# A change to a kernel

A Trainium2 kernel in raw Bass. Each change is traced through the code before it is run; then its result is given, and at the end why.

## The inputs

From the reference program:

~~~python
D_MODEL = 2048
BATCH = 1
SEQ = 256
DEPTH = 2
CHUNK = 64
EPS = 1e-6
NEG_INF = -1e30
RET_HEADS = 8
RET_DK = D_MODEL // 16
RET_DV = D_MODEL // 16
RET_QK = RET_HEADS * RET_DK
RET_WIDTH = RET_HEADS * RET_DV
ROPE_BASE = 10000.0
POOL_WIDTH = D_MODEL - RET_WIDTH
POOL_WINDOWS = (2, 4, 8, 16)
POOL_GROUPS = len(POOL_WINDOWS)
POOL_GROUP_DIM = POOL_WIDTH // POOL_GROUPS
ATTN_HEADS = 32
KV_HEADS = 4
HEAD_DIM = D_MODEL // ATTN_HEADS
WINDOW = 128
WINDOW_CHUNKS = WINDOW // CHUNK
D_FF = 4 * D_MODEL
EVEN_IN = 2 * RET_QK + 2 * RET_WIDTH + POOL_WIDTH
ODD_IN = (ATTN_HEADS + 2 * KV_HEADS) * HEAD_DIM
N_EVEN = (DEPTH + 1) // 2
N_ODD = DEPTH // 2
kernel_name = "hybrid_retention_pool_swa_trunk"
_drawn_inputs = setup_inputs
def setup_inputs(seed: int = 0) -> dict:
    key = jax.random.key(seed)
    ks = jax.random.split(key, 16)
    f32 = jnp.float32
    nrm = lambda k, shape, scale: (jax.random.normal(k, shape, f32) * scale)
    return {
        "x": nrm(ks[0], (BATCH, SEQ, D_MODEL), 1.0),
        "mix_norm": 1.0 + nrm(ks[1], (DEPTH, D_MODEL), 0.05),
        "mlp_norm": 1.0 + nrm(ks[2], (DEPTH, D_MODEL), 0.05),
        "w1": nrm(ks[3], (DEPTH, D_MODEL, D_FF), D_MODEL ** -0.5),
        "w2": nrm(ks[4], (DEPTH, D_FF, D_MODEL), D_FF ** -0.5),
        "rp_w_in": nrm(ks[5], (N_EVEN, D_MODEL, EVEN_IN), D_MODEL ** -0.5),
        "pool_w": nrm(ks[6], (N_EVEN, POOL_GROUPS, POOL_GROUP_DIM, POOL_GROUP_DIM), POOL_GROUP_DIM ** -0.5),
        "pool_scale": 1.0 + nrm(ks[7], (N_EVEN, POOL_WIDTH), 0.1),
        "rp_w_out": nrm(ks[8], (N_EVEN, D_MODEL, D_MODEL), D_MODEL ** -0.5),
        "attn_w_qkv": nrm(ks[9], (N_ODD, D_MODEL, ODD_IN), D_MODEL ** -0.5),
        "attn_b_qkv": nrm(ks[10], (N_ODD, ODD_IN), 0.02),
        "attn_sinks": nrm(ks[11], (N_ODD, ATTN_HEADS), 0.5),
        "attn_w_o": nrm(ks[12], (N_ODD, D_MODEL, D_MODEL), D_MODEL ** -0.5),
        "attn_b_o": nrm(ks[13], (N_ODD, D_MODEL), 0.02),
        "final_norm": 1.0 + nrm(ks[14], (D_MODEL,), 0.05),
    }
def setup_inputs(seed=0):
    import zlib
    import numpy as np
    out = dict(_drawn_inputs(seed))
    spreads = {}
    factors = {'attn_b_qkv': 5.333, 'attn_sinks': 8.0, 'attn_b_o': 4.639}
    for name, (base, spread) in spreads.items():
        noise = np.random.default_rng([zlib.crc32(name.encode()), seed]).standard_normal(out[name].shape)
        drawn = base * np.exp(spread * noise) if base else spread * noise
        out[name] = __import__('jax').numpy.asarray(drawn.astype(out[name].dtype))
    for name, factor in factors.items():
        out[name] = (out[name] * factor).astype(out[name].dtype)
    return out
~~~

## The kernel

This version passes the check below. Parts that the changes do not touch are left out, as marked.

~~~python
from contextlib import ExitStack
import numpy as np
import concourse.bass as bass
from concourse import mybir
F32 = mybir.dt.float32
F32R = mybir.dt.float32r
ACT = mybir.ActivationFunctionType
ALU = mybir.AluOpType
AX_X = mybir.AxisListType.X
P = 128
D = 2048
S = 256
EPS = 1e-6
NEG_INF = -1e30
TT = S // P
KT = D // P
COLS = 512
SLABS = 8
SK = KT // SLABS
RING = 4
G4 = D // COLS
CHUNK = 64
HEADS, DK = 8, 128
POOL_WINDOWS = (2, 4, 8, 16)
PG = 256
TAIL = POOL_WINDOWS[-1]
KV, HD = 4, 64
D_FF = 4 * D
N_IN = 10
N_OUT = N_IN
N_MLP0 = N_OUT + G4
N_QKV = N_MLP0 + 2 * D_FF // COLS
N_WO = N_QKV + 5
N_MLP1 = N_WO + G4
N_END = N_MLP1 + 2 * D_FF // COLS
IN_COLS = [0, 1024, 2048, 512, 1536, 2560, 4096, 4608, 3072, 3584]
IN_POSTS = [1, 2, 2, 3, 4, 4, 4, 4, 5, 6]
def posts(n):
    if isinstance(n, int) and n < N_IN:
        return IN_POSTS[n]
    return n - 3
T_IN, H_IN = 8, 8
T_OUT, H_OUT = T_IN + 20, H_IN + 6
# ... lines 44 to 48 left out
def build_program(nc, x, gains, w1, w2, w_in, pool_w, pool_gain, w_out, w_qkv, b_qkv, sink_cols, w_o, b_o,
                  final_gain, ident_c, rotary_c, decay_c, window_c, out):
    with ExitStack() as ctx:
        def sb(name, shape, dt=F32):
            return ctx.enter_context(nc.sbuf_tensor(name, shape, dt))
        def sem(name):
            return ctx.enter_context(nc.semaphore(name))
# ... lines 56 to 58 left out
        xs = sb("xs", [P, TT, D])
        a_hi = sb("a_hi", [P, KT, S], F32R)
        a_lo = sb("a_lo", [P, KT, S], F32R)
        b_hi = sb("b_hi", [P, KT, S], F32R)
        b_lo = sb("b_lo", [P, KT, S], F32R)
# ... lines 64 to 66 left out
        ident = sb("ident", [P, P])
        gain = sb("gain", [P, 4, KT])
        pool_g = sb("pool_g", [P, 8])
        sinks = sb("sinks", [P, 4 * KV])
        sumsq = sb("sumsq", [P, 5, TT * G4])
        meansq = sb("meansq", [P, 5, TT])
        rms = sb("rms", [P, 5, TT])
        rstd = sb("rstd", [P, 5, TT])
        stat = sb("stat", [P, 4, 8])
        soft = sb("soft", [P, 2, 4, 4])
        scratch = sb("scratch", [P, 12352])
        off = [0]
        def part(*shape):
            n = int(np.prod(shape))
            v = scratch[:, off[0]:off[0] + n]
            off[0] += n
            if len(shape) == 2:
                v = v.rearrange("p (a b) -> p a b", a=shape[0])
            if len(shape) == 3:
                v = v.rearrange("p (a b c) -> p a b c", a=shape[0], b=shape[1])
            return v
# ... lines 88 to 90 left out
        decay = part(HEADS, S)
        window = part(4, 2 * P + TAIL)
        pool_m = part(4, 2, PG)
        trig = part(TT, 2, DK // 2)
        r_p = part(2, S + P)
        diffT = part(4, S)
        rot = part(TT, 4, DK // 2)
        off[0] = 0
        bias = part(2560)
        bo = part(D)
        a_kT = part(KV, 3, P)
        v_pad = part(3 * KV, 3 * HD)
        a_qT = part(2 * 4, P)
        e_buf = part(2 * 4, P + 1)
        probT = part(2 * 4, P)
        fin_gain = bias[:, 0:D]
        acc = ctx.enter_context(nc.psum_tensor("acc", [P, 4 * COLS], F32))
        tb = [ctx.enter_context(nc.psum_tensor(f"tb{i}", [P, COLS], F32)) for i in range(2)]
# ... lines 109 to 114 stand in the diff
        hi_done = sem("hi_done")
        lo_done = sem("lo_done")
        slab_done = sem("slab_done")
        evac_done = sem("evac_done")
        post_done = sem("post_done")
        t_full = sem("t_full")
        t_free = sem("t_free")
        op_hi = sem("op_hi")
        aux_full = sem("aux_full")
        aux_free = sem("aux_free")
        sumsq_done = sem("sumsq_done")
        mean_done = sem("mean_done")
        rms_done = sem("rms_done")
        rstd_done = sem("rstd_done")
        p_done = sem("p_done")
        p_used = sem("p_used")
        o_out = sem("o_out")
        o_centred = sem("o_centred")
        o_square = sem("o_square")
        o_var = sem("o_var")
        o_std = sem("o_std")
        e_in = sem("e_in")
# ... lines 137 to 143 stand in the diff
            return acc[:, bass.ds((n % 2) * (2 * COLS) + t * COLS, COLS)] if not isinstance(n, int) \
                else acc[:, (n % 2) * 2 * COLS + t * COLS:(n % 2) * 2 * COLS + (t + 1) * COLS]
        def cols(t, start, size):
            return t[:, :, start:start + size] if isinstance(start, int) else t[:, :, bass.ds(start, size)]
        def rows(t, start, size):
# ... lines 149 to 159 stand in the diff
                    rr = slice(r, r + SK * P) if isinstance(r, int) else bass.ds(r, SK * P)
                    cc = slice(col, col + COLS) if isinstance(col, int) else bass.ds(col, COLS)
                    sp.dma_start(raw[:, s, :, :],
                                 w[rr, cc].rearrange("(k p) c -> p k c", p=P)).then_inc(raw_in[s], 16)
            for n in range(N_IN):
# ... lines 165 to 167 left out
            def mlp(layer, n0):
                with sp.Fori(0, 4) as q:
                    with sp.Fori(0, G4) as g:
                        load(q * 8 + g + n0, w1[layer], 0, q * D + g * COLS)
                    with sp.Fori(0, G4) as g:
                        load(q * 8 + g + (n0 + 4), w2[layer], q * D, g * COLS)
            mlp(0, N_MLP0)
            load(N_QKV, w_qkv, 0, D)
            for g in range(G4):
                load(g + (N_QKV + 1), w_qkv, 0, g * COLS)
# ... lines 178 to 194 stand in the diff
            pool.wait_ge(mixer_in, 32)
            pool.wait_ge(rstd_done, 3)
            pool.wait_ge(t_free, T_QKV + 2)
            for t in range(TT):
                last = pool.tensor_tensor(xs[:, t, :], xs[:, t, :], bo, ALU.add)
            last.then_inc(bo_added, 1)
            pool.wait_ge(post_done, posts(N_WO - 1))
            pool.dma_start(fin_gain, final_gain.partition_broadcast(P)).then_inc(final_in, 16)
        @block.tensor
        def _(pe):
            def group(n, x_hi, x_lo, after, before={}):
                for s in range(SLABS):
                    if s in before:
                        before[s]()
                    if s == 0 and (not isinstance(n, int) or n >= 2):
                        pe.wait_ge(evac_done, n - 1)
                    pe.wait_ge(lo_done, SLABS * n + s + 1)
                    for k in range(SK):
                        kt = s * SK + k
                        for t in range(TT):
# ... lines 215 to 218 left out
                            mm = pe.matmul(acc_of(n, t), x_lo[:, kt, tok], hi, start=False, stop=(kt == KT - 1))
                    mm.then_inc(slab_done, 1)
                    if s in after:
                        after[s]()
            def transposes(T, src, ready, value):
                pe.wait_ge(ready, value)
                if not isinstance(T, int) or T > 0:
                    pe.wait_ge(t_free, T)
                for k in range(4):
                    for t in range(TT):
                        c = (k % 2) * S + t * P
                        mm = pe.transpose(tb[k // 2][:, c:c + P], src(k, t), ident[:])
                    if k % 2:
                        mm.then_inc(t_full, 1)
            def z_tile(k, t):
                return z[:, t, k * P:(k + 1) * P]
            def zr_tile(k, t):
# ... lines 236 to 245 stand in the diff
            def scores(h2, U, kq_ready):
                pe.wait_ge(t_free, kq_ready)
                if U:
# ... lines 249 to 254 left out
            def values(h2, Hd):
                for i in range(2):
# ... lines 257 to 262 left out
                    mm = pe.matmul(o[1], r_p[:, i, S:S + P], v[1], start=False, stop=True)
                    if h < 3:
                        mm.then_inc(p_used, 1)
# ... lines 266 to 277 left out
            def pooling(n, T, U):
                def differences():
                    pe.wait_ge(evac_done, n)
                    if U:
                        pe.wait_ge(aux_free, U)
                    for c in range(4):
# ... lines 284 to 288 left out
                        mm = pe.matmul(d[:, P:P + TAIL], z0, window[:, g, 2 * P:2 * P + TAIL],
                                       start=False, stop=True, skip_group_check=True)
                        if c % 2:
                            mm.then_inc(aux_full, 1)
                def mapped():
                    pe.wait_ge(aux_free, U + 2)
                    pe.wait_ge(t_free, T)
                    for a in range(2):
                        g = 2 * (n - 7) + a
                        for d in range(2):
                            for c in range(2):
                                mm = pe.matmul(tb[a][:, d * S:(d + 1) * S], pool_m[:, g, c, d * P:(d + 1) * P],
# ... lines 301 to 307 stand in the diff
                elif n in (3, 6):
                    after = retention(n, T, U, Hd)
                    T, U, Hd = T + 2, U + 4, Hd + 4
# ... lines 311 to 321 stand in the diff
            def wide(n0, x_hi, x_lo, T, n_ops):
                with pe.Fori(0, G4 - 1) as i:
                    group(i + (n0 + 1), x_hi, x_lo, z_post(i + (n0 + 1), i * 2 + T) if n_ops else {})
            group(N_OUT, b_hi, b_lo, z_post(N_OUT, T), need(T + 2))
            wide(N_OUT, b_hi, b_lo, T_OUT, 2)
            def mlp(n0, T0):
# ... lines 328 to 338 left out
                n1, T2 = n0 + 24, T1 + 24
# ... lines 340 to 342 left out
            n1, T = mlp(N_MLP0, T_OUT + 6)
# ... lines 344 to 347 left out
            def attention(n, g, T, U):
                def scores(two):
                    pe.wait_ge(aux_free, U + 2 * two)
                    for side in range(2):
                        rows_ = slice(side * HD, (side + 1) * HD)
                        for a in range(2):
                            for c in range(2):
# ... lines 355 to 357 left out
                                mm = pe.matmul(aux[side][:, o:o + P], a_qT[rows_, 4 * a + chunk, :],
                                               a_kT[rows_, g, win, :], start=True, stop=True)
                        mm.then_inc(aux_full, 1)
                def probs(two):
                    T1 = T + 2 + 3 * two
                    pe.wait_ge(t_free, T1)
                    for side in range(2):
                        pe.wait_ge(e_prob, U + 2 * two + side + 1 - U_ATT)
                        for i in range(4):
                            mm = pe.transpose(tb[side][:, i * P:(i + 1) * P], e_buf[:, 4 * side + i, 0:P], ident[:])
                        mm.then_inc(t_full, 1)
                def values(two):
                    T1 = T + 4 + 3 * two
                    pe.wait_ge(t_free, T1)
                    for c in range(2):
                        chunk = 2 * two + c
                        win = (0, 0, 1, 2)[chunk]
                        o = tb[0].rearrange("p (k t) -> p k t", k=4)[:, :, c * CHUNK:(c + 1) * CHUNK]
                        for side in range(2):
                            v = v_pad[:, win * KV + g, (1 - side) * HD:(1 - side) * HD + P]
                            pr = probT[:, 4 * side:4 * side + 4, :].rearrange("p (a c) r -> p a c r", c=2)[:, :, c, :]
                            mm = pe.matmul(o, v, pr, start=(side == 0), stop=(side == 1))
                    mm.then_inc(t_full, 1)
                def run(*steps):
                    return lambda: [f(i) for f, i in steps]
                def queries():
                    transposes(T, z_tile, post_done, posts(n - 1))
# ... lines 385 to 401 stand in the diff
            wide(n1, b_hi, b_lo, T, 0)
        @block.scalar
        def _(act):
            def group(n, after):
                for s in range(SLABS):
                    act.wait_ge(raw_in[s], (n + 1) * 16)
                    if not isinstance(n, int) or n > 0 or s >= RING:
                        act.wait_ge(slab_done, SLABS * n + (s + 1 - RING))
                    act.copy(w_hi[:, s % RING, :, :], raw[:, s, :, :]).then_inc(hi_done, 1)
                    if s in after:
                        for f in after[s]:
                            f()
            def evac(n, func=ACT.Copy, norm=None):
                def run():
                    act.wait_ge(slab_done, SLABS * n)
                    if norm is not None:
                        act.wait_ge(rstd_done, norm + 1)
                    if not isinstance(n, int) or n >= 2:
                        act.wait_ge(post_done, posts(n - 2))
                    for t in range(TT):
                        s = 1.0 if norm is None else rstd[:, norm, t:t + 1]
                        last = act.activation(z[:, t, :], acc_of(n - 1, t), func, scale=s)
                    last.then_inc(evac_done, 1)
                return run
            def split(T, H, hi, kt, scales=None, halves=2):
                def run():
                    for b in range(halves):
# ... lines 429 to 431 left out
                        else:
                            for k in range(2):
                                last = act.activation(rows(hi, kt + 2 * b + k, 1), tb[b][:, k * S:(k + 1) * S]
                                                      .rearrange("p (k t) -> p k t", k=1), ACT.Identity,
                                                      scale=scales(2 * b + k))
                        last.then_inc(op_hi, 1)
                return run
            def squares(norm, g, src, ready, value):
                def run():
                    for t in range(TT):
                        act.drain()
                        if t == 0:
                            act.wait_ge(ready, value)
                        s = t * G4 + g
                        s = sumsq[:, norm, s:s + 1] if isinstance(s, int) else sumsq[:, norm, bass.ds(s, 1)]
                        last = act.activation(junk[:], src(t), ACT.Square, accum_out=s)
                    act.drain().then_inc(sumsq_done, 1)
                return run
            def root(norm):
                def run():
                    act.wait_ge(mean_done, norm + 1)
                    act.activation(rms[:, norm, :], meansq[:, norm, :], ACT.Sqrt).then_inc(rms_done, 1)
                return run
            def gain_of(layer, g):
                def one(k):
# ... lines 457 to 465 stand in the diff
                    for b in range(2):
                        act.wait_ge(t_full, T + b + 1)
                        act.copy(dst[:, 2 * b:2 * b + 2, :], tb[b].rearrange("p (k t) -> p k t", k=2)) \
                           .then_inc(t_free, 1)
                return run
            def results(T, half):
                def run():
                    act.wait_ge(t_full, T + 2)
                    for t in range(TT):
                        act.copy(r_o[:, t, half * COLS:(half + 1) * COLS], tb[t][:]).then_inc(t_free, 1)
                    act.drain().then_inc(o_out, 1)
                return run
            def deviations(half):
                def run():
                    act.wait_ge(o_centred, half + 1)
                    for t in range(TT):
                        last = act.activation(diffT[:, 2 * t:2 * t + 2, :].rearrange("p a b -> p (a b)"),
                                              r_o[:, t, half * COLS:(half + 1) * COLS], ACT.Square)
                    last.then_inc(o_square, 1)
                return run
            def o_root(half):
                def run():
                    act.wait_ge(o_var, half + 1)
                    act.activation(stat[:, 2, :], stat[:, 1, :], ACT.Sqrt).then_inc(o_std, 1)
                return run
            def differences(U):
                def run():
                    for b in range(2):
                        act.wait_ge(aux_full, U + b + 1)
                        act.copy(diffT[:, 2 * b:2 * b + 2, :], aux[b].rearrange("p (k t) -> p k t", k=2)) \
                           .then_inc(aux_free, 1)
                return run
            U = 0
# ... lines 499 to 510 stand in the diff
                elif n in (3, 6):
                    after = {2: [evac(n, ACT.Identity, 0)], 7: [results(T, n // 6)]}
                    T, U = T + 2, U + 4
                elif n in (7, 8):
                    after = {2: [evac(n, ACT.Identity, 0)], 4: [differences(U)],
# ... lines 516 to 519 left out
                    T, H, U = T + 2, H + 2, U + 2
# ... lines 521 to 566 left out
            def keys(T):
                def run():
                    for b in range(2):
                        act.wait_ge(t_full, T + b + 1)
                        src = tb[b].rearrange("p (g t) -> p g t", g=2)
                        dst = a_kT[:, 2 * b:2 * b + 2, :, :]
                        act.copy(dst[:, :, 0, :], src[:, :, 0:P])
                        act.copy(dst[:, :, 2, :], src[:, :, P:S])
                        act.copy(dst[:, :, 1, 0:CHUNK], src[:, :, 2 * CHUNK:3 * CHUNK])
                        act.copy(dst[:, :, 1, CHUNK:P], src[:, :, CHUNK:2 * CHUNK])
                        act.drain().then_inc(t_free, 1)
# ... lines 578 to 580 left out
            U = 0
            def attention(n, g, T, H, U):
                def queries():
                    for b in range(2):
                        act.wait_ge(t_full, T + b + 1)
                        act.mul(a_qT[:, 4 * b:4 * b + 4, :].rearrange("p c (k q) -> p k c q", k=2),
                                tb[b].rearrange("p (k c q) -> p k c q", k=2, c=4), HD ** -0.5).then_inc(t_free, 1)
                def exps(two):
                    for side in range(2):
                        act.wait_ge(e_in, U + 2 * two + side + 1)
                        e = e_buf[:, 4 * side:4 * side + 4, :]
                        act.activation(e, e, ACT.Exp).then_inc(e_exp, 1)
                def probs(two):
                    for side in range(2):
                        act.wait_ge(t_full, T + 2 + 3 * two + side + 1)
                        act.copy(probT[:, 4 * side:4 * side + 4, :], tb[side].rearrange("p (k t) -> p k t", k=4)) \
                           .then_inc(t_free, 1)
                def result(two):
# ... lines 599 to 611 stand in the diff
            with act.Fori(0, 3) as i:
                n = i + (n1 + 1)
                group(n, {2: [evac(n)], 3: [squares(4, i, lambda t: z[:, t, :], post_done, posts(n - 1))]})
# ... lines 615 to 620 stand in the diff
                for s in range(SLABS):
                    dve.wait_ge(hi_done, SLABS * n + (s + 1))
                    dve.tensor_tensor(w_lo[:, s % RING, :, :], raw[:, s, :, :],
                                      w_hi[:, s % RING, :, :].bitcast(F32), ALU.subtract).then_inc(lo_done, 1)
                    if s in after:
                        for f in after[s]:
                            f()
            def split(H, hi, lo, kt, scales=None):
                def run():
                    for b in range(2):
                        dve.wait_ge(op_hi, H + b + 1)
                        if scales is None:
                            last = dve.tensor_tensor(rows(lo, kt + 2 * b, 2), tb[b].rearrange("p (k t) -> p k t", k=2),
                                                     rows(hi, kt + 2 * b, 2).bitcast(F32), ALU.subtract)
                        else:
                            for k in range(2):
                                last = dve.scalar_tensor_tensor(
# ... lines 638 to 641 left out
                        last.then_inc(t_free, 1)
                return run
            def gain_of(layer, g):
                def one(k):
                    c = g * 4 + k
                    return gain[:, layer, c:c + 1] if isinstance(c, int) else gain[:, layer, bass.ds(c, 1)]
                return one
            def mean(norm):
                def run():
                    dve.wait_ge(sumsq_done, G4 * (norm + 1))
                    dve.tensor_reduce(meansq[:, norm, :], sumsq[:, norm, :].rearrange("p (t g) -> p t g", g=G4),
                                      AX_X, ALU.add)
                    dve.drain()
                    dve.tensor_scalar(meansq[:, norm, :], meansq[:, norm, :], 1.0 / D, EPS, ALU.mult, ALU.add) \
                       .then_inc(mean_done, 1)
                return run
            def inverse(norm):
                def run():
# ... lines 660 to 668 stand in the diff
                    dve.wait_ge(evac_done, n)
                    half = DK // 2
                    src = [z[:].rearrange("p t (h d) -> p t h d", h=4)[:, :, :, i * half:(i + 1) * half] for i in (0, 1)]
                    dst = [zr[:].rearrange("p t (h d) -> p t h d", h=4)[:, :, :, i * half:(i + 1) * half] for i in (0, 1)]
# ... lines 673 to 682 left out
                    dve.drain().then_inc(post_done, 1)
# ... lines 684 to 702 left out
                def run():
                    o = heads_of(half)
                    dve.wait_ge(o_out, half + 1)
                    dve.tensor_reduce(per_head(0), o, AX_X, ALU.add)
                    dve.drain()
                    dve.tensor_scalar(stat[:, 0, :], stat[:, 0, :], 1.0 / DK, None, ALU.mult)
                    dve.drain()
                    dve.tensor_tensor(o, o, per_head(0).unsqueeze(3).broadcast_to([P, TT, 4, DK]), ALU.subtract) \
                       .then_inc(o_centred, 1)
                return run
            def variance(half):
                def run():
                    dve.wait_ge(o_square, half + 1)
                    sq = diffT.rearrange("p (t a) (h d) -> p t a h d", t=TT, h=2)
                    dve.tensor_reduce(stat[:, 1, :], diffT.rearrange("p a (h d) -> p (a h) d", h=2), AX_X, ALU.add)
                    dve.drain()
                    dve.tensor_scalar(stat[:, 1, :], stat[:, 1, :], 1.0 / DK, EPS, ALU.mult, ALU.add) \
                       .then_inc(o_var, 1)
                return run
            def scale(half):
                def run():
                    o = heads_of(half)
                    dve.wait_ge(o_std, half + 1)
                    dve.reciprocal(stat[:, 3, :], stat[:, 2, :])
                    dve.drain()
                    dve.tensor_tensor(o, o, per_head(3).unsqueeze(3).broadcast_to([P, TT, 4, DK]), ALU.mult)
                return run
            def gate(n, half):
                def run():
                    dve.wait_ge(evac_done, n)
                    dve.drain()
                    dve.tensor_tensor(z[:], z[:], r_o[:, :, half * COLS:(half + 1) * COLS], ALU.mult) \
                       .then_inc(post_done, 1)
                return run
            U = 0
# ... lines 738 to 746 stand in the diff
                        after[7] = [scale(0)]
                elif n in (3, 6):
                    after = {3: [decays(n // 6, 0, U)], 5: [decays(n // 6, 1, U + 2)]}
                    U += 4
# ... lines 751 to 763 left out
            def x_add(n, g, keep):
                def run():
                    dve.wait_ge(evac_done, n)
                    xg = cols(xs, g * COLS, COLS)
                    add = dve.tensor_tensor(xg, xg, z[:], ALU.add)
                    if not keep:
                        add.then_inc(post_done, 1)
                        return
                    dve.drain()
                    dve.tensor_copy(z[:], xg).then_inc(post_done, 1)
                return run
# ... lines 775 to 820 left out
            def keys_values():
                dve.wait_ge(evac_done, N_QKV + 1)
# ... lines 823 to 830 left out
                for win, t, lo, hi in ((0, 0, 0, P), (2, 1, 0, P), (1, 1, 0, CHUNK), (1, 0, CHUNK, P)):
                    v = z[lo:hi, t, 256:512].rearrange("p (g d) -> p g d", g=KV)
                    last = dve.tensor_tensor(v_pad[lo:hi, win * KV:(win + 1) * KV, HD:2 * HD], v, vb[lo:hi], ALU.add)
                dve.drain().then_inc(post_done, 1)
            group(N_QKV + 1, {2: [keys_values]})
            def attention(n, g, H, U):
                def queries():
                    dve.wait_ge(evac_done, n)
                    b = bias[:, g * COLS:(g + 1) * COLS].unsqueeze(1).broadcast_to([P, TT, COLS])
                    dve.tensor_tensor(z[:], z[:], b, ALU.add).then_inc(post_done, 1)
                def softmax(two):
                    for side in range(2):
                        u = U + 2 * two + side
                        s4 = aux[side].rearrange("p (k l) -> p k l", k=4)
                        e = e_buf[:, 4 * side:4 * side + 4, :]
                        sink = sinks[:, 4 * g + 2 * side:4 * g + 2 * side + 2].unsqueeze(2).broadcast_to([P, 2, 2])
                        top, m = soft[:, side, 0, :], soft[:, side, 1, :]
                        m22 = m.rearrange("p (a c) -> p a c", a=2)
                        dve.wait_ge(aux_full, 12 + u + 1)
                        if two == 0:
                            dve.memset(s4.rearrange("p (a c) l -> p a c l", c=2)[:, :, 0, CHUNK:P], NEG_INF)
# ... lines 852 to 856 left out
                        dve.tensor_tensor(e[:, :, P:P + 1].rearrange("p (a c) l -> p a (c l)", a=2), sink, m22, ALU.subtract)
                        dve.tensor_tensor(e[:, :, 0:P], s4, m.unsqueeze(2).broadcast_to([P, 4, P]), ALU.subtract) \
                           .then_inc(aux_free, 1)
                        dve.drain().then_inc(e_in, 1)
                    for side in range(2):
                        u = U + 2 * two + side
                        e = e_buf[:, 4 * side:4 * side + 4, :]
                        total, inv = soft[:, side, 2, :], soft[:, side, 3, :]
                        dve.wait_ge(e_exp, u + 1)
                        dve.tensor_reduce(total, e, AX_X, ALU.add)
                        dve.drain()
                        dve.reciprocal(inv, total)
                        dve.drain()
                        dve.tensor_tensor(e[:, :, 0:P], e[:, :, 0:P], inv.unsqueeze(2).broadcast_to([P, 4, P]),
                                          ALU.mult).then_inc(e_prob, 1)
                def result(two):
                    dve.wait_ge(op_hi, H + two + 1)
# ... lines 874 to 900 stand in the diff
    ang = np.arange(S, dtype=np.float32)[:, None] * inv_freq[None, :]
    t = np.stack([np.cos(ang), np.sin(ang)], axis=1)
    return np.ascontiguousarray(t.reshape(TT, P, 2, half).transpose(1, 0, 2, 3).astype(np.float32))
def decay_table():
# ... lines 905 to 907 left out
    later = g ** (P + i - j)
# ... lines 909 to 926 left out
    gains = np.ascontiguousarray(norms.reshape(4, KT, P).transpose(2, 0, 1))
# ... lines 928 to 945 left out
~~~

## The check

Each version is built for the chip and then run in the instruction-level simulator with its race detector on. The run must end, and the outputs must be finite and agree with the reference within bounds. A version can fail by a data race, a semaphore race, a deadlock, NaN or inf, wrong values, a read of memory that it has not written, or a refusal by the build. The simulator fills memory that was never written with NaN and refuses most reads of bytes that still belong to an earlier tile.

## Change 1, to the kernel above

~~~diff
--- before.py
+++ after.py
@@ -109,6 +109,7 @@
         aux = [ctx.enter_context(nc.psum_tensor(f"aux{i}", [P, COLS], F32)) for i in range(2)]
         raw_in = [sem(f"raw_in{i}") for i in range(SLABS)]
         x_in = [sem(f"x_in{i}") for i in range(G4)]
+        first_in = sem("first_in")
         const_in = sem("const_in")
         mixer_in = sem("mixer_in")
         final_in = sem("final_in")
@@ -137,7 +138,8 @@
         e_exp = sem("e_exp")
         e_prob = sem("e_prob")
         bo_added = sem("bo_added")
-        out_ready = sem("out_ready")
+        out_ready0 = sem("out_ready0")
+        out_ready1 = sem("out_ready1")
         out_sent = sem("out_sent")
         block = ctx.enter_context(nc.Block())
         def acc_of(n, t):
@@ -149,11 +151,11 @@
             return t[:, start:start + size, :] if isinstance(start, int) else t[:, bass.ds(start, size), :]
         @block.sync
         def _(sp):
-            for g in range(G4):
-                sp.dma_start(xs[:, :, g * COLS:(g + 1) * COLS],
-                             x[:, g * COLS:(g + 1) * COLS].rearrange("(t p) c -> p t c", p=P)).then_inc(x_in[g], 16)
             def load(n, w, row, col, turn=0):
                 for s in range(SLABS):
+                    if isinstance(n, int) and n == 0 and s % 2 == 0:
+                        c = slice(s // 2 * COLS, (s // 2 + 1) * COLS)
+                        sp.dma_start(xs[:, :, c], x[:, c].rearrange("(t p) c -> p t c", p=P)).then_inc(x_in[s // 2], 16)
                     if not isinstance(n, int) or n >= 1:
                         sp.wait_ge(lo_done, SLABS * (n - 1) + s + 1)
                     r = row + (s + turn) % SLABS * SK * P
@@ -178,17 +180,18 @@
             for g in range(G4):
                 load(g + N_WO, w_o, 0, g * COLS)
             mlp(1, N_MLP1)
-            for t in range(TT):
-                sp.wait_ge(out_ready, t + 1)
-                sp.dma_start(out[t * P:(t + 1) * P, :], xs[:, t, :]).then_inc(out_sent, 16)
-            sp.wait_ge(out_sent, 16 * TT)
+            for h in range(2):
+                c = slice(h * (D // 2), (h + 1) * (D // 2))
+                for t, ready in enumerate((out_ready0, out_ready1)):
+                    sp.wait_ge(ready, h + 1)
+                    sp.dma_start(out[t * P:(t + 1) * P, c], xs[:, t, c]).then_inc(out_sent, 16)
+            sp.wait_ge(out_sent, 16 * 4)
         @block.gpsimd
         def _(pool):
-            for dst, src in ((ident[:], ident_c), (gain[:], gains), (trig, rotary_c), (decay, decay_c),
+            for dst, src in ((trig, rotary_c), (decay, decay_c),
                              (window, window_c), (pool_g[:], pool_gain), (sinks[:], sink_cols)):
                 pool.dma_start(dst, src).then_inc(const_in, 16)
-            pool.dma_start(pool_m, pool_w.rearrange("g (c p) d -> p g c d", p=P)
-                           .rearrange("p g c d -> p g c d")).then_inc(const_in, 16)
+            pool.dma_start(pool_m, pool_w.rearrange("g (c p) d -> p g c d", p=P)).then_inc(const_in, 16)
             pool.wait_ge(slab_done, SLABS * (N_OUT + 1))
             pool.dma_start(bias, b_qkv.partition_broadcast(P)).then_inc(mixer_in, 16)
             pool.dma_start(bo, b_o.partition_broadcast(P)).then_inc(mixer_in, 16)
@@ -236,10 +239,14 @@
                 return zr[:, t, k * P:(k + 1) * P]
             def z_post(n, T):
                 return {1: lambda: transposes(T, z_tile, post_done, posts(n - 1))}
-            pe.wait_ge(const_in, 16 * 8)
-            for j in range(G4):
-                transposes(2 * j, lambda k, t: xs[:, t, (4 * j + k) * P:(4 * j + k + 1) * P], x_in[j], 16)
-            pe.wait_ge(t_free, T_IN)
+            def x_quarter(j):
+                return lambda: transposes(2 * j, lambda k, t: xs[:, t, (4 * j + k) * P:(4 * j + k + 1) * P], x_in[j], 16)
+            def x_split(j):
+                return lambda: pe.wait_ge(t_free, 2 * j + 2)
+            pe.wait_ge(first_in, 32)
+            x_quarter(0)()
+            group(0, a_hi, a_lo, {2 * j - 2: x_quarter(j) for j in range(1, G4)}, {2 * j: x_split(j) for j in range(G4)})
+            pe.wait_ge(const_in, 16 * 6)
             T, U, Hd = T_IN, 0, 0
             def rot_post(n, T):
                 return {2: lambda: transposes(T, zr_tile, post_done, posts(n - 1))}
@@ -301,7 +308,7 @@
                                                diffT[:, 2 * a + c, :], start=(c == 0), stop=(c == 1))
                         mm.then_inc(t_full, 1)
                 return {1: differences, 3: mapped}
-            for n in range(N_IN):
+            for n in range(1, N_IN):
                 if n in (1, 2, 4, 5):
                     after = rot_post(n, T)
                     T += 2
@@ -311,11 +318,9 @@
                 elif n in (7, 8):
                     after = pooling(n, T, U)
                     T, U = T + 2, U + 2
-                elif n == 9:
+                else:
                     after = z_post(n, T)
                     T += 2
-                else:
-                    after = {}
                 group(n, a_hi, a_lo, after)
             def need(T):
                 return {6: lambda: pe.wait_ge(t_free, T)}
@@ -385,17 +390,24 @@
                 def scores0():
                     pe.wait_ge(t_free, T + 2)
                     scores(0)
-                return {1: queries, 2: scores0, 3: run((probs, 0), (scores, 1)), 4: run((values, 0)),
-                        5: run((probs, 1), (values, 1))}
+                if n == N_WO:
+                    return {1: [queries], 2: [scores0], 3: [run((scores, 1))], 4: [run((probs, 0))],
+                            5: [run((values, 0), (probs, 1), (values, 1))]}, {}
+                return {1: [queries], 2: [scores0], 4: [run((scores, 1))], 6: [run((probs, 0))], 7: [run((values, 0))]}, \
+                    {0: [run((probs, 1))], 1: [run((values, 1))]}
             group(N_QKV + 1, a_hi, a_lo, {2: lambda: transposes(T, zr_tile, post_done, posts(N_QKV))})
             T += 2
             U = U_ATT = 12
+            late = {}
             for g in range(KV):
                 n = N_QKV + 2 + g
+                steps, later = attention(n, g, T, U)
+                after = {s: (lambda fs: lambda: [f() for f in fs])(late.get(s, []) + steps.get(s, [])) for s in range(SLABS)}
+                late = later
                 if n < N_WO:
-                    group(n, a_hi, a_lo, attention(n, g, T, U))
+                    group(n, a_hi, a_lo, after)
                 else:
-                    group(n, b_hi, b_lo, attention(n, g, T, U), need(T + 8))
+                    group(n, b_hi, b_lo, after, need(T + 8))
                 T, U = T + 8, U + 4
             wide(N_WO, b_hi, b_lo, T, 2)
             n1, T = mlp(N_MLP1, T + 6)
@@ -457,9 +469,10 @@
                     c = g * 4 + k
                     return gain[:, layer, c:c + 1] if isinstance(c, int) else gain[:, layer, bass.ds(c, 1)]
                 return one
-            act.wait_ge(const_in, 16 * 8)
-            for j in range(G4):
-                split(2 * j, 2 * j, a_hi, 4 * j, gain_of(0, j))()
+            act.dma_start(ident[:], ident_c).then_inc(first_in, 16)
+            act.dma_start(gain[:], gains).then_inc(first_in, 16)
+            act.wait_ge(first_in, 32)
+            split(0, 0, a_hi, 0, gain_of(0, 0))()
             T, H = T_IN, H_IN
             def copies(T, dst):
                 def run():
@@ -499,12 +512,15 @@
             for n in range(N_IN):
                 after = {}
                 if n == 0:
-                    after = {s: [squares(0, s, lambda t, s=s: xs[:, t, s * COLS:(s + 1) * COLS], x_in[s], 16)]
-                             for s in range(G4)}
-                    after[6] = [root(0)]
+                    after = {2 * j - 1: [split(2 * j, 2 * j, a_hi, 4 * j, gain_of(0, j))] for j in range(1, G4)}
+                    for g, slot in enumerate((4, 6, 6, 7)):
+                        after[slot] = after.get(slot, []) + [
+                            squares(0, g, lambda t, g=g: xs[:, t, g * COLS:(g + 1) * COLS], x_in[g], 16)]
                 elif n in (1, 2, 4, 5):
                     after = {2: [evac(n, ACT.Identity, 0)], 5: [copies(T, r_qT if n in (1, 4) else r_kT)]}
                     T += 2
+                    if n == 1:
+                        after[0] = [root(0)]
                     if n == 4:
                         after[3] = [deviations(0)]
                         after[6] = [o_root(0)]
@@ -599,13 +615,19 @@
                     act.wait_ge(t_full, T + 4 + 3 * two + 1)
                     act.copy(b_hi[:, 4 * g:4 * g + 4, two * P:(two + 1) * P],
                              tb[0].rearrange("p (k t) -> p k t", k=4)).then_inc(op_hi, 1)
-                return {2: [evac(n, ACT.Identity, 2)], 3: [queries], 4: [lambda: exps(0)],
-                        5: [lambda: probs(0), lambda: exps(1)], 6: [lambda: result(0)],
-                        7: [lambda: probs(1), lambda: result(1)]}
+                first, last = [lambda: exps(0)], [lambda: probs(1)]
+                second, half = [lambda: exps(1)], [lambda: result(0)]
+                if n == N_WO:
+                    return {2: [evac(n, ACT.Identity, 2)], 3: [queries], 4: first, 5: second + [lambda: probs(0)],
+                            6: half, 7: last + [lambda: result(1)]}, {}
+                return {2: [evac(n, ACT.Identity, 2)], 3: [queries], 4: first, 6: second, 7: [lambda: probs(0)]}, \
+                    {0: half, 1: last, 2: [lambda: result(1)]}
+            late = {}
             for g in range(KV):
                 n = N_QKV + 2 + g
-                group(n, attention(n, g, T, H, U))
-                T, H, U = T + 8, H + 2, U + 4
+                steps, later = attention(n, g, T, H, U)
+                group(n, {s: late.get(s, []) + steps.get(s, []) for s in range(SLABS)})
+                T, H, U, late = T + 8, H + 2, U + 4, later
             x_posts(N_WO, 3, 3, T, H)
             T, H = T + 6, H + 6
             n1, T, H = mlp(N_MLP1, 3, 3, 4, T, H)
@@ -615,6 +637,10 @@
             evac(N_END)()
             squares(4, 3, lambda t: z[:, t, :], post_done, posts(N_END - 1))()
             root(4)()
+            act.wait_ge(rstd_done, 5)
+            for h in range(2):
+                c = slice(h * (D // 2), (h + 1) * (D // 2))
+                act.activation(xs[:, 1, c], xs[:, 1, c], ACT.Copy, scale=rstd[:, 4, 1:2]).then_inc(out_ready1, 1)
         @block.vector
         def _(dve):
             def group(n, after):
@@ -660,9 +686,8 @@
                     dve.wait_ge(rms_done, norm + 1)
                     dve.reciprocal(rstd[:, norm, :], rms[:, norm, :]).then_inc(rstd_done, 1)
                 return run
-            dve.wait_ge(const_in, 16 * 8)
-            for j in range(G4):
-                split(2 * j, a_hi, a_lo, 4 * j, gain_of(0, j))()
+            dve.wait_ge(first_in, 32)
+            split(0, a_hi, a_lo, 0, gain_of(0, 0))()
             H = H_IN
             def rotate(n):
                 def run():
@@ -738,9 +763,12 @@
             for n in range(N_IN):
                 after = {}
                 if n == 0:
-                    after = {5: [mean(0)], 7: [inverse(0)]}
+                    after = {2 * j - 1: [split(2 * j, a_hi, a_lo, 4 * j, gain_of(0, j))] for j in range(1, G4)}
                 elif n in (1, 2, 4, 5):
                     after = {2: [rotate(n)]}
+                    if n == 1:
+                        after[0] = [mean(0), lambda: dve.wait_ge(const_in, 16 * 6)]
+                        after[1] = [inverse(0)]
                     if n == 4:
                         after[1] = [centre(0)]
                         after[4] = [variance(0)]
@@ -874,27 +902,40 @@
                     tok = slice(two * P, (two + 1) * P)
                     dve.tensor_tensor(b_lo[:, 4 * g:4 * g + 4, tok], tb[0].rearrange("p (k t) -> p k t", k=4),
                                       b_hi[:, 4 * g:4 * g + 4, tok].bitcast(F32), ALU.subtract).then_inc(t_free, 1)
-                return {2: [queries], 4: [lambda: softmax(0)], 5: [lambda: softmax(1)], 6: [lambda: result(0)],
-                        7: [lambda: result(1)]}
-            U = 0
+                if n == N_WO:
+                    return {2: [queries], 4: [lambda: softmax(0)], 5: [lambda: softmax(1)],
+                            6: [lambda: result(0)], 7: [lambda: result(1)]}, {}
+                return {2: [queries], 4: [lambda: softmax(0)], 6: [lambda: softmax(1)]}, \
+                    {0: [lambda: result(0)], 2: [lambda: result(1)]}
+            U, late = 0, {}
             for g in range(KV):
                 n = N_QKV + 2 + g
-                group(n, attention(n, g, H, U))
-                H, U = H + 2, U + 4
+                steps, later = attention(n, g, H, U)
+                group(n, {s: late.get(s, []) + steps.get(s, []) for s in range(SLABS)})
+                H, U, late = H + 2, U + 4, later
             dve.wait_ge(bo_added, 1)
             x_posts(N_WO, 3, H)
             H += 6
             n1, H = mlp(N_MLP1, 3, 3, H)
+            dve.wait_ge(final_in, 16)
+            def x_final(n, g):
+                def run():
+                    dve.wait_ge(evac_done, n)
+                    xg = cols(xs, g * COLS, COLS)
+                    dve.tensor_tensor(z[:], z[:], xg, ALU.add).then_inc(post_done, 1)
+                    dve.wait_ge(post_done, posts(n - 1))
+                    fg = fin_gain[:, bass.ds(g * COLS, COLS)] if not isinstance(g, int) else fin_gain[:, g * COLS:]
+                    dve.tensor_tensor(xg, z[:], fg.unsqueeze(1).broadcast_to([P, TT, COLS]), ALU.mult)
+                return run
             with dve.Fori(0, 3) as i:
-                group(i + (n1 + 1), {2: [x_add(i + (n1 + 1), i, True)]})
-            x_add(N_END, 3, True)()
+                group(i + (n1 + 1), {2: [x_final(i + (n1 + 1), i)]})
+            x_final(N_END, 3)()
             mean(4)()
             inverse(4)()
             dve.drain()
-            dve.wait_ge(final_in, 16)
-            for t in range(TT):
-                dve.scalar_tensor_tensor(out=xs[:, t, :], in0=xs[:, t, :], scalar=rstd[:, 4, t:t + 1],
-                                         in1=fin_gain, op0=ALU.mult, op1=ALU.mult).then_inc(out_ready, 1)
+            for h in range(2):
+                c = slice(h * (D // 2), (h + 1) * (D // 2))
+                dve.tensor_scalar(xs[:, 0, c], xs[:, 0, c], rstd[:, 4, 0:1], None, ALU.mult).then_inc(out_ready0, 1)
 def rotary_table():
     half = DK // 2
     inv_freq = (np.float32(10000.0) ** (-np.arange(half, dtype=np.float32) / np.float32(half))).astype(np.float32)
~~~

### Trace

1. Hunks in order.
- Semaphores: `first_in` is added; `out_ready` becomes `out_ready0` and `out_ready1`.
- Sync: the x quarters move inside `load(0, ...)` at s = 0, 2, 4, 6. The output goes out in four half-row DMAs.
- GpSimd: `ident` and `gain` leave the `const_in` list, so six DMAs remain.
- PE start: `x_quarter`/`x_split` are interleaved with `group(0, ...)`, and `const_in` is awaited at 96 afterwards.
- PE loop: it starts at n = 1.
- PE attention: the steps are spread over slots, some deferred to the next group through `late`.
- ACT start: two DMAs on `first_in`; splits 1 to 3 move into group 0 and the squares shift to its slots 4, 6, 6, 7; `root(0)` moves to group 1.
- ACT attention: new slots. ACT end: it scales `xs[:, 1, c]`.
- DVE: start splits, `mean(0)`/`inverse(0)`, attention slots, `x_final`, and scaling of `xs[:, 0, c]`.

2. Start: can group 0 stall? `x_quarter(0)` fills tb0 and tb1, so t_full is 1, 2. ACT `split(0, 0, ...)` and DVE `split(0, ...)` bring t_free to 2, which `before[0]` awaits. After slab 0, `x_quarter(1)` waits t_free 2 and x_in[1]. Sync issues that DMA at s = 2, and n = 0 has no lo_done wait. ACT runs split 1 after its s = 1 copy, DVE after its s = 1 subtraction, and `before[2]` waits t_free 4. Middle trip: ACT's s = 4 copy needs slab_done 1, and PE's `before[4]` needs t_free 6 from split 2, which both engines run after s = 3. Last: `x_quarter(3)` comes after slab 4. That slab needs lo_done 5, which DVE gives before split 3 at its s = 5. Then t_free is 8 for `before[6]`. No cycle appears.

3. Does each slab read a written operand? Slab s uses kt 2s and 2s+1, and quarter j covers kt 4j..4j+3, which are slabs 2j and 2j+1. The DVE split waits op_hi before it frees the bank, so t_free covers both a_hi and a_lo. The operands are ordered.

4. Constants: `first_in` reaches 32 only with both DMAs, and PE, ACT and DVE all wait for 32. The `const_in` count is trig, decay, window, pool_g, sinks and pool_m: six, 96. DVE waits at n = 1 slot 0, before `rotate` in slot 2. ACT has lost its own const_in wait. Its later constant use would follow a t_full or aux_full that PE raised after `pe.wait_ge(const_in, 16 * 6)`; the exact scale reads are in left-out lines.

5. Norm 0: the squares sit in ACT slots 4, 6, 6, 7 of group 0, four sumsq_done in all. In group 1 DVE runs mean after s = 0, ACT runs root after its s = 0, and DVE runs inverse after s = 1. `evac(1, ACT.Identity, 0)` in slot 2 needs rstd_done 1, and ACT's s = 1 copy comes after root. This chain advances.

6. Attention on PE, g = 0. The tb turns are: queries T..T+2, probs(0) T+2, values(0) T+4, probs(1) T+5, values(1) T+7, next queries T+8. The deferred order is late[0] = probs(1), then late[1] = values(1), placed ahead of the new queries in slot 1. The t_full and t_free numbering therefore keeps its order.

7. What does `e_buf` hold? It is `part(2*4, P + 1)`, and every user indexes `4 * side`, never `two`. The two halves of a group therefore share the same 8 rows. Question: does softmax(1) wait until probs(0) has read softmax(0)'s rows?
   - Before, PE slot 3 was `run((probs, 0), (scores, 1))`. The scores(1) matmuls followed the probs(0) transposes on PE, and DVE softmax(1) began with `dve.wait_ge(aux_full, 12 + u + 1)`, raised by scores(1). MATMULs complete in program order, as the Trainium skill's TensorE page has it, so that wait also covered the transposes' reads.
   - Now PE has `4: [run((scores, 1))], 6: [run((probs, 0))]`. The scores(1) increments come ahead of the transposes that read e_buf.

8. Run g = 0, DVE U = 0. DVE slot 4: softmax(0) waits aux_full 13 and 14, fills e_buf, and raises e_prob to 2. PE slot 4: scores(1) waits aux_free U+2 = 14, which those softmax subtractions give, and raises aux_full to 15 and 16. DVE slot 6: after the s = 6 subtraction, softmax(1) waits aux_full 15, already satisfied, then writes `e[:, :, P:P + 1]` and `e[:, :, 0:P]` for side 0, and likewise side 1 at 16. PE slot 6: only after slab 6's matmuls, which themselves need that s = 6 lo_done, does probs(0) run `pe.transpose(..., e_buf[:, 4 * side + i, 0:P], ident[:])`. The DVE write and the PE read both follow the same lo_done event and nothing places one before the other.

9. Can another wait close it? probs(0) waits t_free and e_prob >= U + side + 1 - U_ATT = 1, 2. Both precede softmax(1) and neither holds DVE back. ACT exps(1) waits e_in, which comes after DVE's write. ACT probs(0) waits t_full, but it raises t_free, which no printed softmax line awaits. Five lines inside softmax are left out, after the memset and before the subtractions. The printed neighbours need only the maximum there, and the old PE order already made any further wait needless. The visible lines leave the overlap open.

10. The last group has it too: for n == N_WO, PE runs scores(1) in slot 3 and probs(0) in slot 4, while DVE runs softmax(1) in slot 5 on aux_full alone. Across groups the case is different: softmax(0) of g+1 needs scores(0) in PE slot 2, after probs(1) in slot 0, so that pair is ordered.

11. probT and a_qT: ACT's probs(1) copy waits a t_full that PE raises after values(0), and the next queries' t_full comes after both scores. Both buffers are ordered.

12. `x_final`: z is rewritten as z + xg, post_done rises, and DVE waits on its own count posts(n-1) before `xg = z * fg`. Can evac(n+1) overwrite z during that read? It needs slab_done 8(n+1), hence group n's later lo_done from the same FIFO DVE, issued behind the multiply. For fin_gain, `final_in` is awaited before the loop. The slice for g = 3 is 1536:2048, 512 columns.

13. End: the drain in mean(4) follows the last xs write, and the reciprocal raises rstd_done to 5 after it. ACT waits 5 before touching `xs[:, 1, c]`; DVE drains before `xs[:, 0, c]`. Each ready semaphore has one incrementing engine, and out_sent reaches 64 from four DMAs.

14. Weighing: startup and the tail hold together and no wait cycle was found. The fault met first should be e_buf in the first attention group, DVE softmax(1) writing against PE probs(0) reading. The missing order holds on every schedule, so the race detector should report it; wrong probabilities are the secondary effect. The remaining doubt is the five unseen lines in softmax.

Verdict before the run: it fails with a data race (chance of passing: 7 in 100).

### Result

The version failed with a data race.

~~~text
RaceCondition: Single-core race (core 0)
WRITE(scratch) without proper synchronization with prior op READ(scratch) which is PE instruction #5077, but this WRITE is only synchronized with PE instructions through #5048.
Prior Instruction I-3911 :  PE Matmult wait:S[e_prob]>=1 out=[dt.float32@tb0_set:[[512, 128], [1, 128]]] in=[dt.float32@ident_set:[[128, 128], [1, 128]], dt.float32@scratch_set+9472:[[12352, 128], [1, 128]]] start_tensor_calc=True stop_tensor_calc=True is_transpose=True tile_size=(128, 128) tile_position=(0, 0) 
Current Instruction I-9119 : DVE TensorTensor out=[dt.float32@scratch_set+9472:[[12352, 128], [129, 4], [1, 128]]] in=[dt.float32@aux0_set:[[512, 128], [1, 512]], dt.float32@soft_set+4:[[32, 128], [1, 4], [0, 128]]] op=AluOpType.subtract  update:S[aux_free]++1
~~~

## Trying a fix

Steps 7 and 8 found it, and step 10 its copy at `n == N_WO`. scratch+9472 is `e_buf` row 0 (2560+2048+1536+2304+1024). READ #5077 is a `probs(0)` transpose; the DVE subtraction, in `softmax(1)`, is ordered only through PE #5048. Both slot tables need `probs(0)` ahead of `scores(1)`.

~~~diff
--- before.py
+++ after.py
@@ -392,7 +392,7 @@
                     scores(0)
                 if n == N_WO:
-                    return {1: [queries], 2: [scores0], 3: [run((scores, 1))], 4: [run((probs, 0))],
+                    return {1: [queries], 2: [scores0], 4: [run((probs, 0), (scores, 1))],
                             5: [run((values, 0), (probs, 1), (values, 1))]}, {}
-                return {1: [queries], 2: [scores0], 4: [run((scores, 1))], 6: [run((probs, 0))], 7: [run((values, 0))]}, \
+                return {1: [queries], 2: [scores0], 6: [run((probs, 0), (scores, 1))], 7: [run((values, 0))]}, \
                     {0: [run((probs, 1))], 1: [run((values, 1))]}
             group(N_QKV + 1, a_hi, a_lo, {2: lambda: transposes(T, zr_tile, post_done, posts(N_QKV))})
~~~

The `aux_full` wait of `softmax(1)` again covers both `probs(0)` reads. A new stall is unlikely: in slot 6 DVE waits for PE after giving the s = 6 `lo_done`, and PE needs only `softmax(0)` and the freed bank; slots 4 and 5 of `N_WO` agree. Turn counts stay. A second fault hidden in the later attention groups or in the rewritten tail is the main risk. Chance of passing: 87 in 100.

The patched version passed the check.

The run confirms the cure at both slot tables together; the `n == N_WO` one was not tested alone, and the patched version was not run on a chip. The patch gives up part of the spread: scores(1) moves from slot 4 to 6, and from 3 to 4 at `N_WO`. "Both slot tables need `probs(0)` ahead of `scores(1)`" is too strong: a DVE wait on the transposes' `t_full` in softmax(1) would also order the pair.

## Why change 1 failed

The old order `run((probs, 0), (scores, 1))` protected the shared rows in that way alone.

The order is missing on a chip too: the Trainium skill's overview calls unsynchronised access by two engines a real hazard, and no printed wait holds DVE back until probs(0) has read the rows. How often it would strike there is not run.

The trace in hindsight. Step 7 decided it by asking whether softmax(1) waits for probs(0); step 8 ran it with the right counts. Its "already satisfied" is not forced: DVE's s = 6 subtraction implies only that slab 2 is done, so softmax(1) may still wait there for scores(1). The race with the later transposes is the same.

Step 9 left five unseen softmax lines open; the message settles that none of them orders the pair. Step 4 also left scale reads in unseen lines.

Step 10's second site, the `n == N_WO` group, is not in the message, which names one pair; the patched version reorders that group as well. The start and the tail that steps 2 to 5, 12 and 13 examined are not touched by the patch, and the patched version passed the simulator with them.

To carry over. When a change moves the work that reads a shared buffer behind the work whose semaphore the next writer waits on, check whether that wait had been covering the read only through engine order.
